# Post-norm residual step: normalised products moved from SBUF into PSUM, and GpSimd's weight-split work moved behind the norm

A Trainium2 kernel in raw Bass, reviewed for correctness before it was run.

## The reference

~~~python
import jax, jax.numpy as jnp
from jax import lax
import numpy as np
import math
D_MODEL = 1024
BATCH = 1
SEQ = 256
DEPTH = 2
N_MIXERS = 2
N_META = 16
N_HEADS = 16
QK_NOPE_DIM = 64
QK_ROPE_DIM = 32
QK_HEAD_DIM = QK_NOPE_DIM + QK_ROPE_DIM
V_HEAD_DIM = 64
Q_LORA_RANK = 384
KV_LORA_RANK = 256
ROPE_THETA = 10000.0
Q_BLOCK = 128
POOL_WINDOWS = (2, 4, 8, 16)
N_POOL_GROUPS = len(POOL_WINDOWS)
POOL_GROUP_DIM = D_MODEL // N_POOL_GROUPS
D_FF = 2816
CONV_WIDTH = 3
NORM_EPS = 1e-6
N_MLA_LAYERS = len(range(0, DEPTH, N_MIXERS))
N_POOL_LAYERS = DEPTH - N_MLA_LAYERS
def rmsnorm(x, g):
    xf = x.astype(jnp.float32)
    y = xf * lax.rsqrt(jnp.mean(xf * xf, axis=-1, keepdims=True) + NORM_EPS)
    return (y * g.astype(jnp.float32)).astype(x.dtype)
def rope_tables(length):
    inv = 1.0 / (ROPE_THETA ** (jnp.arange(0, QK_ROPE_DIM, 2, dtype=jnp.float32) / QK_ROPE_DIM))
    ang = jnp.arange(length, dtype=jnp.float32)[:, None] * inv[None, :]
    return jnp.cos(ang), jnp.sin(ang)
def apply_rope(x, cos, sin):
    xf = x.astype(jnp.float32)
    x1, x2 = jnp.split(xf, 2, axis=-1)
    c = cos[None, :, None, :]
    s = sin[None, :, None, :]
    return jnp.concatenate([x1 * c - x2 * s, x2 * c + x1 * s], axis=-1).astype(x.dtype)
def mla_mixer(h, w_dqkv, q_norm, w_uq, kv_norm, w_ukv, w_o, cos, sin):
    B, L, _ = h.shape
    a = h @ w_dqkv
    c_q, c_kv, k_rope = jnp.split(a, [Q_LORA_RANK, Q_LORA_RANK + KV_LORA_RANK], axis=-1)
    c_q = rmsnorm(c_q, q_norm)
    c_kv = rmsnorm(c_kv, kv_norm)
    q = (c_q @ w_uq).reshape(B, L, N_HEADS, QK_HEAD_DIM)
    q = jnp.concatenate([q[..., :QK_NOPE_DIM], apply_rope(q[..., QK_NOPE_DIM:], cos, sin)], axis=-1)
    kv = (c_kv @ w_ukv).reshape(B, L, N_HEADS, QK_NOPE_DIM + V_HEAD_DIM)
    k_nope, v = jnp.split(kv, [QK_NOPE_DIM], axis=-1)
    k_rope = apply_rope(k_rope[:, :, None, :], cos, sin)
    k = jnp.concatenate([k_nope, jnp.broadcast_to(k_rope, (B, L, N_HEADS, QK_ROPE_DIM))], axis=-1)
    scale = QK_HEAD_DIM ** -0.5
    outs = []
    for start in range(0, L, Q_BLOCK):
        end = start + Q_BLOCK
        qb = q[:, start:end]
        kb = k[:, :end]
        vb = v[:, :end]
        s = jnp.einsum('bqhd,bkhd->bhqk', qb, kb).astype(jnp.float32) * scale
        mask = jnp.arange(start, end)[:, None] >= jnp.arange(end)[None, :]
        s = jnp.where(mask[None, None], s, -jnp.inf)
        p = jax.nn.softmax(s, axis=-1).astype(vb.dtype)
        outs.append(jnp.einsum('bhqk,bkhd->bqhd', p, vb))
    o = jnp.concatenate(outs, axis=1).reshape(B, L, N_HEADS * V_HEAD_DIM)
    return o @ w_o
def pool_mixer(h, w_group, scale):
    B, L, D = h.shape
    hf = h.astype(jnp.float32).reshape(B, L, N_POOL_GROUPS, POOL_GROUP_DIM)
    csum = jnp.cumsum(hf, axis=1)
    t = jnp.arange(1, L + 1, dtype=jnp.float32)
    means = []
    for g, w in enumerate(POOL_WINDOWS):
        cg = csum[:, :, g, :]
        prev = jnp.pad(cg[:, :L - w], ((0, 0), (w, 0), (0, 0)))
        cnt = jnp.minimum(t, float(w))[None, :, None]
        means.append((cg - prev) / cnt)
    pooled = jnp.stack(means, axis=2)
    mixed = (pooled - hf).astype(h.dtype)
    y = jnp.einsum('blgc,gcd->blgd', mixed, w_group).reshape(B, L, D)
    return y * scale
def conv_ffn(h, w_up, conv_w, conv_b, w_down):
    L = h.shape[1]
    u = h @ w_up
    up = jnp.pad(u, ((0, 0), (CONV_WIDTH - 1, 0), (0, 0)))
    u = conv_b + sum(conv_w[j] * up[:, j:j + L] for j in range(CONV_WIDTH))
    gate, val = jnp.split(u, 2, axis=-1)
    return (jax.nn.silu(gate) * val) @ w_down
def first_inputs(seed: int = 0) -> dict:
    key = jax.random.key(seed)
    ks = jax.random.split(key, 24)
    f32 = jnp.float32
    def nrm(k, shape, fan_in):
        return jax.random.normal(k, shape, f32) * (fan_in ** -0.5)
    def gain(k, shape, s=0.05):
        return 1.0 + s * jax.random.normal(k, shape, f32)
    return {
        "x": jax.random.normal(ks[0], (BATCH, SEQ, D_MODEL), f32),
        "meta_tokens": jax.random.normal(ks[1], (N_META, D_MODEL), f32),
        "norm_mix_pre": gain(ks[2], (DEPTH, D_MODEL)),
        "norm_mix_post": gain(ks[3], (DEPTH, D_MODEL)),
        "norm_ffn_pre": gain(ks[4], (DEPTH, D_MODEL)),
        "norm_ffn_post": gain(ks[5], (DEPTH, D_MODEL)),
        "mla_w_dqkv": nrm(ks[6], (N_MLA_LAYERS, D_MODEL, Q_LORA_RANK + KV_LORA_RANK + QK_ROPE_DIM), D_MODEL),
        "mla_q_norm": gain(ks[7], (N_MLA_LAYERS, Q_LORA_RANK)),
        "mla_w_uq": nrm(ks[8], (N_MLA_LAYERS, Q_LORA_RANK, N_HEADS * QK_HEAD_DIM), Q_LORA_RANK),
        "mla_kv_norm": gain(ks[9], (N_MLA_LAYERS, KV_LORA_RANK)),
        "mla_w_ukv": nrm(ks[10], (N_MLA_LAYERS, KV_LORA_RANK, N_HEADS * (QK_NOPE_DIM + V_HEAD_DIM)), KV_LORA_RANK),
        "mla_w_o": nrm(ks[11], (N_MLA_LAYERS, N_HEADS * V_HEAD_DIM, D_MODEL), N_HEADS * V_HEAD_DIM),
        "pool_w_group": nrm(ks[12], (N_POOL_LAYERS, N_POOL_GROUPS, POOL_GROUP_DIM, POOL_GROUP_DIM), POOL_GROUP_DIM),
        "pool_scale": gain(ks[13], (N_POOL_LAYERS, D_MODEL), 0.1),
        "ffn_w_up": nrm(ks[14], (DEPTH, D_MODEL, 2 * D_FF), D_MODEL),
        "ffn_conv_w": nrm(ks[15], (DEPTH, CONV_WIDTH, 2 * D_FF), CONV_WIDTH),
        "ffn_conv_b": 0.01 * jax.random.normal(ks[16], (DEPTH, 2 * D_FF), f32),
        "ffn_w_down": nrm(ks[17], (DEPTH, D_FF, D_MODEL), D_FF),
    }
def first_block(x, meta_tokens, norm_mix_pre, norm_mix_post, norm_ffn_pre, norm_ffn_post,
              mla_w_dqkv, mla_q_norm, mla_w_uq, mla_kv_norm, mla_w_ukv, mla_w_o,
              pool_w_group, pool_scale, ffn_w_up, ffn_conv_w, ffn_conv_b, ffn_w_down):
    B, S, D = x.shape
    L = N_META + S
    L_pad = -(-L // Q_BLOCK) * Q_BLOCK
    meta = jnp.broadcast_to(meta_tokens.astype(x.dtype)[None], (B, N_META, D))
    h = jnp.concatenate([meta, x, jnp.zeros((B, L_pad - L, D), x.dtype)], axis=1)
    cos, sin = rope_tables(L_pad)
    for i in range(DEPTH):
        j = i // N_MIXERS
        a = rmsnorm(h, norm_mix_pre[i])
        if i % N_MIXERS == 0:
            m = mla_mixer(a, mla_w_dqkv[j], mla_q_norm[j], mla_w_uq[j], mla_kv_norm[j],
                          mla_w_ukv[j], mla_w_o[j], cos, sin)
        else:
            m = pool_mixer(a, pool_w_group[j], pool_scale[j])
        h = h + rmsnorm(m, norm_mix_post[i])
        f = conv_ffn(rmsnorm(h, norm_ffn_pre[i]), ffn_w_up[i], ffn_conv_w[i], ffn_conv_b[i], ffn_w_down[i])
        h = h + rmsnorm(f, norm_ffn_post[i])
    return h[:, N_META:L]
DEPTH_2 = 1
GLA_HEADS = 4
GLA_DK = 64
GLA_DV = 128
GLA_QK_DIM = GLA_HEADS * GLA_DK
GLA_V_DIM = GLA_HEADS * GLA_DV
GATE_RANK = 16
GATE_NORMALIZER = 16.0
CHUNK = 64
CONV_DIM = 512
IN_SPLITS = (GLA_QK_DIM, GLA_QK_DIM, GLA_V_DIM, GLA_V_DIM, GATE_RANK, CONV_DIM, CONV_DIM, CONV_DIM)
IN_DIM = sum(IN_SPLITS)
MIX_DIM = GLA_V_DIM + CONV_DIM
FFN_HIDDEN = int(math.ceil(8 * D_MODEL / 3 / 256) * 256)
PLE_DIM = 256
def _rmsnorm(x, g):
    xf = x.astype(jnp.float32)
    xf = xf * lax.rsqrt(jnp.mean(xf * xf, axis=-1, keepdims=True) + NORM_EPS)
    return (xf * g.astype(jnp.float32)).astype(x.dtype)
def _gla_chunked(q, k, v, log_a):
    b_, s_, h_, dk = q.shape
    dv = v.shape[-1]
    n = s_ // CHUNK
    def to_chunks(t):
        return t.reshape(b_, n, CHUNK, h_, t.shape[-1]).transpose(1, 0, 3, 2, 4)
    causal = jnp.tril(jnp.ones((CHUNK, CHUNK), dtype=bool))[:, :, None]
    def step(state, inp):
        qc, kc, vc, gc = inp
        bcum = jnp.cumsum(gc, axis=2)
        diff = bcum[:, :, :, None, :] - bcum[:, :, None, :, :]
        decay = jnp.where(causal, jnp.exp(jnp.where(causal, diff, 0.0)), 0.0)
        scores = jnp.einsum('bhtd,bhsd,bhtsd->bhts', qc, kc, decay)
        o_intra = jnp.einsum('bhts,bhsv->bhtv', scores, vc)
        o_inter = jnp.einsum('bhtd,bhdv->bhtv', qc * jnp.exp(bcum), state)
        b_last = bcum[:, :, -1, :]
        k_dec = kc * jnp.exp(b_last[:, :, None, :] - bcum)
        new_state = jnp.exp(b_last)[..., None] * state + jnp.einsum('bhsd,bhsv->bhdv', k_dec, vc)
        return new_state, o_intra + o_inter
    s0 = jnp.zeros((b_, h_, dk, dv), jnp.float32)
    _, o = lax.scan(step, s0, (to_chunks(q), to_chunks(k), to_chunks(v), to_chunks(log_a)))
    return o.transpose(1, 0, 3, 2, 4).reshape(b_, s_, h_, dv)
def _causal_depthwise_conv(u, w):
    return lax.conv_general_dilated(
        u, w[:, None, :].astype(u.dtype), window_strides=(1,),
        padding=[(CONV_WIDTH - 1, 0)],
        dimension_numbers=('NWC', 'WIO', 'NWC'),
        feature_group_count=u.shape[-1])
def second_inputs(seed: int = 0) -> dict:
    key = jax.random.key(seed)
    ks = jax.random.split(key, 20)
    nrm = lambda k, shape, scale: jax.random.normal(k, shape, jnp.float32) * scale
    gain = lambda k, shape: 1.0 + 0.05 * jax.random.normal(k, shape, jnp.float32)
    return {
        "x": nrm(ks[0], (BATCH, SEQ, D_MODEL), 1.0),
        "p": nrm(ks[1], (DEPTH_2, BATCH, SEQ, PLE_DIM), 1.0),
        "ln1_g": gain(ks[2], (DEPTH_2, D_MODEL)),
        "w_in": nrm(ks[3], (DEPTH_2, D_MODEL, IN_DIM), D_MODEL ** -0.5),
        "w_gate_up": nrm(ks[4], (DEPTH_2, GATE_RANK, GLA_QK_DIM), GATE_RANK ** -0.5),
        "b_gate": nrm(ks[5], (DEPTH_2, GLA_QK_DIM), 0.1),
        "conv_w": nrm(ks[6], (DEPTH_2, CONV_WIDTH, CONV_DIM), CONV_WIDTH ** -0.5),
        "gn_g": gain(ks[7], (DEPTH_2, GLA_DV)),
        "w_out": nrm(ks[8], (DEPTH_2, MIX_DIM, D_MODEL), MIX_DIM ** -0.5),
        "ln2_g": gain(ks[9], (DEPTH_2, D_MODEL)),
        "w_gate_upffn": nrm(ks[10], (DEPTH_2, D_MODEL, 2 * FFN_HIDDEN), D_MODEL ** -0.5),
        "w_down": nrm(ks[11], (DEPTH_2, FFN_HIDDEN, D_MODEL), FFN_HIDDEN ** -0.5),
        "ln3_g": gain(ks[12], (DEPTH_2, D_MODEL)),
        "w_ple_gate": nrm(ks[13], (DEPTH_2, D_MODEL, D_MODEL), D_MODEL ** -0.5),
        "w_ple_proj": nrm(ks[14], (DEPTH_2, PLE_DIM, D_MODEL), PLE_DIM ** -0.5),
        "lnf_g": gain(ks[15], (D_MODEL,)),
    }
def second_block(x, p, ln1_g, w_in, w_gate_up, b_gate, conv_w, gn_g, w_out, ln2_g,
              w_gate_upffn, w_down, ln3_g, w_ple_gate, w_ple_proj, lnf_g):
    b_, s_, _ = x.shape
    offsets = list(np.cumsum(IN_SPLITS)[:-1])
    h = x
    for i in range(DEPTH_2):
        u = _rmsnorm(h, ln1_g[i])
        proj = u @ w_in[i]
        q, k, v, g, g_lr, cb, cc, cx = jnp.split(proj, offsets, axis=-1)
        gate_logits = (g_lr @ w_gate_up[i] + b_gate[i]).astype(jnp.float32)
        log_a = jax.nn.log_sigmoid(gate_logits) / GATE_NORMALIZER
        qh = q.astype(jnp.float32).reshape(b_, s_, GLA_HEADS, GLA_DK) * (GLA_DK ** -0.5)
        kh = k.astype(jnp.float32).reshape(b_, s_, GLA_HEADS, GLA_DK)
        vh = v.astype(jnp.float32).reshape(b_, s_, GLA_HEADS, GLA_DV)
        ah = log_a.reshape(b_, s_, GLA_HEADS, GLA_DK)
        o = _gla_chunked(qh, kh, vh, ah).astype(x.dtype)
        gh = g.reshape(b_, s_, GLA_HEADS, GLA_DV)
        o = _rmsnorm(o, gn_g[i]) * jax.nn.silu(gh)
        o = o.reshape(b_, s_, GLA_V_DIM)
        y = cb * _causal_depthwise_conv(cc * cx, conv_w[i])
        mix = jnp.concatenate([o, y], axis=-1) @ w_out[i]
        h = h + mix
        u2 = _rmsnorm(h, ln2_g[i])
        a, bb = jnp.split(u2 @ w_gate_upffn[i], 2, axis=-1)
        h = h + (jax.nn.silu(a) * bb) @ w_down[i]
        u3 = _rmsnorm(h, ln3_g[i])
        gate = jax.nn.sigmoid(u3 @ w_ple_gate[i])
        h = h + gate * (p[i] @ w_ple_proj[i])
    return _rmsnorm(h, lnf_g)
def setup_inputs(seed=0):
    out = dict(first_inputs(seed))
    for name, value in second_inputs(seed + 1).items():
        if name != "x":
            out[name + "_2"] = value
    return out
def reference(
    x, meta_tokens, norm_mix_pre, norm_mix_post, norm_ffn_pre, norm_ffn_post, mla_w_dqkv,
    mla_q_norm, mla_w_uq, mla_kv_norm, mla_w_ukv, mla_w_o, pool_w_group, pool_scale, ffn_w_up,
    ffn_conv_w, ffn_conv_b, ffn_w_down, p_2, ln1_g_2, w_in_2, w_gate_up_2, b_gate_2, conv_w_2,
    gn_g_2, w_out_2, ln2_g_2, w_gate_upffn_2, w_down_2, ln3_g_2, w_ple_gate_2, w_ple_proj_2,
    lnf_g_2,
):
    x = first_block(
        x, meta_tokens, norm_mix_pre, norm_mix_post, norm_ffn_pre, norm_ffn_post, mla_w_dqkv,
        mla_q_norm, mla_w_uq, mla_kv_norm, mla_w_ukv, mla_w_o, pool_w_group, pool_scale,
        ffn_w_up, ffn_conv_w, ffn_conv_b, ffn_w_down,
    )
    return second_block(
        x, p_2, ln1_g_2, w_in_2, w_gate_up_2, b_gate_2, conv_w_2, gn_g_2, w_out_2, ln2_g_2,
        w_gate_upffn_2, w_down_2, ln3_g_2, w_ple_gate_2, w_ple_proj_2, lnf_g_2,
    )
_drawn_inputs = setup_inputs
def setup_inputs(seed=0):
    import zlib
    import numpy as np
    out = dict(_drawn_inputs(seed))
    spreads = {}
    factors = {'ffn_conv_b': 4.541, 'b_gate_2': 7.221, 'gn_g_2': 7.096, 'ln2_g_2': 3.187, 'ln3_g_2': 8.0}
    for name, (base, spread) in spreads.items():
        noise = np.random.default_rng([zlib.crc32(name.encode()), seed]).standard_normal(out[name].shape)
        drawn = base * np.exp(spread * noise) if base else spread * noise
        out[name] = __import__('jax').numpy.asarray(drawn.astype(out[name].dtype))
    for name, factor in factors.items():
        out[name] = (out[name] * factor).astype(out[name].dtype)
    return out
~~~

## The kernel before

This version passed the check below.

Parts that the change does not touch are left out, as marked.

~~~python
from contextlib import ExitStack
import numpy as np
import concourse.bass as bass
from concourse import mybir
F32 = mybir.dt.float32
F32R = mybir.dt.float32r
I32 = mybir.dt.int32
ALU = mybir.AluOpType
ACT = mybir.ActivationFunctionType
AX = mybir.AxisListType.X
LOOPED = ("e", "fpost0", "fpost1")
P = 128
D = 1024
DC = D // P
META, SEQ = 16, 256
T1 = META + SEQ
HISTORY = 2
FF = 2816
FC = FF // P
NH, NOPE, ROPE, VD = 16, 64, 32, 64
QR, KVR = 384, 256
QC, KC = QR // P, KVR // P
TQ = 96
QT = [(0, 96), (96, 96), (192, 80)]
TT = [(0, P), (P, P), (2 * P, T1 - 2 * P)]
WIN_AT = [0, T1, T1 + (T1 - P)]
WIN = T1 + (T1 - P) + (T1 - 2 * P)
PTOFF = [0, T1, T1 + 176]
SCALE = float(NOPE + ROPE) ** -0.5
EPS = 1e-6
WINDOWS = (2, 4, 8, 16)
GH, GDK, GDV = 4, 64, 128
FAR, DIAGONAL = 7, 8
LEVEL_ORDER = [DIAGONAL] + list(range(8))
FIRST_LEVEL = LEVEL_ORDER[0]
LEVEL_BEFORE = {b: a for a, b in zip(LEVEL_ORDER, LEVEL_ORDER[1:])}
SLOT = 24 * P
NORM_BANK, R_BANK = 6, 7
GUESS, GUESS_A, GUESS_B = 0x5F1FFFF9, 0.703952253, 2.38924456
FACTOR = -GUESS_A * 3.0 / 8.0
PIECES = DC // 2
OVER_D, OVER_Q, OVER_KV, OVER_HEAD = range(4)
MEAN_OF = (D, QR, KVR, GDV)
PCOLS = {}
# ... lines 45 to 50 left out
NPAR = _place([("mix_pre0", 8), ("mix_pre1", 8), ("mix_post0", 8), ("mix_post1", 8),
# ... lines 52 to 56 left out
STREAM = [
# ... lines 58 to 60 left out
    ("up0", FC, 16, 2, "v"), ("down0", DC, 22, 1, "a"),
    ("pool", 1, 16, 2 * len(TT) + 8, "a"),
    ("up1", FC, 16, 2, "v"), ("down1", DC, 22, 1, "a"),
    ("gin_a", 1, 24, 3, "v"), ("gin_k", 1, 16, 2, "v"), ("gin_v", 2, 16, 2, "a"),
# ... lines 65 to 70 left out
FIRST_UNIT, FIRST_BLOCK, UNITS, BLOCKS = {}, {}, [], []
for _name, _units, _tiles, _blocks, _eng in STREAM:
    FIRST_UNIT[_name], FIRST_BLOCK[_name] = len(UNITS), len(BLOCKS)
    for _u in range(_units):
        _n = len(UNITS)
        for _b in range(_blocks):
            BLOCKS.append(dict(unit=_n, eng=_eng, bank=(3 * (_n % 2) + _b) % 6,
                               freed=1 + sum(1 for x in BLOCKS if x["eng"] == _eng)))
        UNITS.append(dict(name=_name, u=_u, tiles=_tiles, first=len(BLOCKS) - _blocks, blocks=_blocks))
BY_NAME = {s[0]: s for s in STREAM}
# ... lines 81 to 102 left out
def program(nc, dram, marks, final):
    ctx = ExitStack()
    with ctx:
        def sb(name, shape, dt=F32, stack=None):
            return (stack or ctx).enter_context(nc.sbuf_tensor(name, shape, dt))
        def sem(name):
            return ctx.enter_context(nc.semaphore(name))
        step_sems = {e: sem(f"{e}_steps") for e in ("vector", "scalar", "pool", "tensor")}
        def done(name, i=None):
            engine, n, loop = marks.get(name, ("scalar", 1, None))
# ... lines 113 to 153 left out
        Q = sb("q_heads", [96, NH, T1], stack=mla)
        K = sb("k_heads", [96, NH, T1], stack=mla)
        V = sb("v_tokens", [96, 3, D], stack=mla)
# ... lines 157 to 171 left out
        PT = sb("probs_t", [96, 2, 528], stack=att)
# ... lines 173 to 191 left out
        bank = [ctx.enter_context(nc.psum_tensor(f"bank{b}", [P, 512], F32)) for b in range(8)]
# ... lines 193 to 201 left out
        def _(sp):
# ... lines 203 to 211 left out
            for name, units, tiles, _, _ in STREAM:
# ... lines 213 to 235 left out
                if name == "down1":
                    sp.wait_ge(products, through(FIRST_UNIT["pool"]))
                    sp.dma_start(lmask[:, :, :], dram["lmask"]).then_inc(tables_in, 16)
                    sp.dma_start(wgu[:, :], dram["wgu"]).then_inc(tables_in, 16)
# ... lines 240 to 261 left out
        def _(pe):
            S = Steps("tensor", step_sems["tensor"], marks)
# ... lines 264 to 279 left out
            def unit(n, T, xs, chunk_ready=None, middle=None, i=None, order=None):
                U = UNITS[n]
# ... lines 282 to 297 left out
            def blocks_in_turn(n, T, operands, kc):
                U = UNITS[n]
# ... lines 300 to 308 left out
            def norm_sums(name, after, squares, last_chunk=False, over_what=None):
                n, sums = len(squares), bank[NORM_BANK]
                what = over_what or [OVER_D] * n
                pe.wait_ge(*done(after))
# ... lines 313 to 324 left out
            def norm_rows(name, outs):
                pe.wait_ge(*done(f"{name} inverse"))
                for c, out in enumerate(outs):
                    last = nc.tensor.matmul(out, ny[:, c:c + 1].to_broadcast([P, P]), row_ident[:, 0:out.shape[1]],
# ... lines 329 to 340 left out
            def ffn_up(l, T, sums_name):
                n0 = FIRST_UNIT[f"up{l}"]
                us = (uh, ul)
                unit(n0, T, us, u_ready(sums_name))
                norm_sums(sums_name, f"{sums_name} acc {DC - 2}", squares(0, T), True)
                unit(n0 + 1, T, us, None, lambda: norm_rows(sums_name, token_rows(R_BANK, T)))
                with pe.Fori(0, (FC - 2) // 2) as i:
                    for k in range(2):
                        unit(n0 + 2 + k, T, us, i=i)
            def ffn_down(l, T):
                n0 = FIRST_UNIT[f"down{l}"]
                def x_ready(j):
                    k, i = up_place(j + 1 if l < 2 else j)
                    pe.wait_ge(*done(f"x high {l} {k}", i))
                    pe.wait_ge(*done(f"x low {l} {k}", i))
                unit(n0, T, (xh, xl), x_ready)
                unit(n0 + 1, T, (xh, xl))
                with pe.Fori(0, (DC - 2) // 2) as i:
                    for k in range(2):
                        unit(n0 + 2 + k, T, (xh, xl), i=i)
            pe.wait_ge(*done("constants"))
            n = FIRST_UNIT["dq"]
            def piece_ready(k):
# ... lines 364 to 369 left out
                u_ready("a0")(k)
            unit(n, T1, (uh, ul), piece_ready)
            norm_sums("a0", f"a0 acc {DC - 2}", squares(0, T1), True)
            unit(n + 1, T1, (uh, ul), None, lambda: norm_rows("a0", token_rows(R_BANK, T1)))
            unit(n + 2, T1, (uh, ul), None,
                 lambda: norm_sums("c", "kv squares", squares(0, T1) + squares(1, T1),
                                   over_what=[OVER_Q] * 3 + [OVER_KV] * 3))
            norm_rows("c", token_rows(R_BANK, T1) + token_rows(NORM_BANK, T1, P))
            for k in range(QC):
                u_ready("c")(k)
# ... lines 380 to 402 left out
            for s in range(-1, NH + 2):
                if s + 1 < NH:
                    g = s + 1
                    X, Y = bank[g % 2], bank[2 + g % 2]
# ... lines 407 to 442 left out
            for u in range(4):
                unit(n + u, T1, (uh, ul), att_ready if u == 0 else None)
            norm_sums("post0", f"post0 acc {DC - 2}", squares(0, T1), True)
            norm_rows("post0", token_rows(R_BANK, T1))
            ffn_up(0, T1, "f0")
            ffn_down(0, T1)
            norm_sums("fpost0", f"fpost0 acc {DC - 2}", squares(0, T1), True)
            norm_rows("fpost0", token_rows(R_BANK, T1))
            n = FIRST_UNIT["pool"]
            first = UNITS[n]["first"]
            parts_ready(n)
# ... lines 454 to 471 left out
            for c in range(DC):
# ... lines 473 to 480 left out
                last.then_inc(products, 1)
            norm_sums("post1", f"post1 acc {DC - 2}", squares(0, T1), True)
            norm_rows("post1", token_rows(R_BANK, T1))
            ffn_up(1, SEQ + HISTORY, "f1")
            ffn_down(1, SEQ)
            norm_sums("fpost1", f"fpost1 acc {DC - 2}", squares(0, SEQ), True)
            norm_rows("fpost1", token_rows(R_BANK, SEQ))
            def level(l):
                if l == DIAGONAL:
# ... lines 490 to 510 left out
            T = SEQ
            us = (uh, ul)
            unit(n, T, us, u_ready("g"))
            norm_sums("g", f"g acc {DC - 2}", squares(0, T), True)
            unit(n + 1, T, us, None, lambda: norm_rows("g", token_rows(R_BANK, T)))
            pe.wait_ge(freed["v"], BLOCKS[FIRST_BLOCK["gin_a"]]["freed"])
            pe.wait_ge(tables_in, 16 * 7)
# ... lines 518 to 554 left out
            level(LEVEL_ORDER[0])
            unit(FIRST_UNIT["gin_g"], T, us)
            level(LEVEL_ORDER[1])
            unit(FIRST_UNIT["gin_g"] + 1, T, us, None, lambda: level(LEVEL_ORDER[2]))
            level(LEVEL_ORDER[3])
            unit(FIRST_UNIT["gin_c"], T, us, None, lambda: level(LEVEL_ORDER[4]))
            level(LEVEL_ORDER[5])
            unit(FIRST_UNIT["gin_c"] + 1, T, us, None, lambda: level(LEVEL_ORDER[6]))
            level(LEVEL_ORDER[7])
            unit(FIRST_UNIT["gin_c"] + 2, T, us, None, lambda: level(LEVEL_ORDER[8]))
            gla_out()
            unit(FIRST_UNIT["gin_c"] + 3, T, us, None, gla_norm_sums)
            gla_norm_rows()
            def mix_ready(k):
# ... lines 569 to 571 left out
            for u in range(4):
                unit(FIRST_UNIT["wout"] + u, T, (xh, xl), mix_ready if u == 0 else None,
                     order=(4, 5, 6, 0, 1, 2, 3, 7) if u == 0 else None)
            for k in range(2):
# ... lines 576 to 580 left out
            n = FIRST_UNIT["pgate"]
            unit(n, T, us, u_ready("e"))
            norm_sums("e", f"e acc {DC - 2}", squares(0, T), True)
            unit(n + 1, T, us, None, lambda: norm_rows("e", token_rows(R_BANK, T)))
            unit(n + 2, T, us)
            unit(n + 3, T, us)
            norm_sums("out", f"out acc {DC - 2}", squares(0, T), True)
            norm_rows("out", token_rows(R_BANK, T))
        @block.scalar
        def _(act):
            S = Steps("scalar", step_sems["scalar"], marks)
# ... lines 592 to 623 left out
            def post(name, c, n, b, gain, k=None, i=None, stride=0, scale=None):
                T = SEQ if name == "fpost1" else T1
# ... lines 626 to 637 left out
            def ffn_up(l, T, conv, skip=0):
# ... lines 639 to 643 left out
                def turn(j, place, before):
                    k, i = place
                    n = n0 + (j if i is None else 2 + int(k[1]))
                    U = UNITS[n]
# ... lines 648 to 650 left out
                    if conv:
                        if before is not None:
                            act.wait_ge(*done(f"x full {l} {k}", i))
                        for hf in range(2):
                            B = BLOCKS[U["first"] + hf]
# ... lines 656 to 666 left out
                def silu(n, i, k):
                    B = BLOCKS[UNITS[n]["first"]]
# ... lines 669 to 730 left out
            for s in range(NH + 4):
# ... lines 732 to 740 left out
                if s < NH:
                    act.wait_ge(*done(f"neg max {s}"))
                    X, Y = bank[s % 2], bank[2 + s % 2]
# ... lines 744 to 753 left out
            for u in range(4):
                n = FIRST_UNIT["wo"] + u
                for b in range(2):
                    post("post0", 2 * u + b, n, FIRST_BLOCK["wo"] + 2 * u + b, "mix_post0")
                high(n + 2)
            for c in range(DC):
# ... lines 760 to 767 left out
            for half in range(2):
                for t, (t0, nt_) in enumerate(TT):
                    b = FIRST_BLOCK["pool"] + half * len(TT) + t
                    block_done(b)
                    nc.scalar.activation(pz[0:nt_, t, half * 512:(half + 1) * 512], bank[BLOCKS[b]["bank"]][0:nt_, :],
                                         ACT.Copy, scale=nr[0:nt_, t:t + 1]).then_inc(freed["a"], 1)
            act.wait_ge(*done("pool gains"))
            n = FIRST_UNIT["pool"]
            for b in range(8):
                post("post1", b, n, FIRST_BLOCK["pool"] + 2 * len(TT) + b, psg[:, b:b + 1], scale=pcol("pool_scale", b))
            high(n + 2)
            for c in range(DC):
# ... lines 780 to 783 left out
            T = SEQ
# ... lines 785 to 802 left out
            def level_exps(l):
                B = 1 << l
# ... lines 805 to 888 left out
        @block.vector
        def _(dve):
            S = Steps("vector", step_sems["vector"], marks)
            def low(n, i=None, first=None, middle=None):
                cols, split = vector_cols(n), 0
                if first:
                    split = first_half(n)
                    dve.wait_ge(*done(first, i))
                    nc.vector.tensor_tensor(wl[n % 2][:, 0:split], raw[n % 2][:, 0:split],
                                            wh[n % 2][:, 0:split].bitcast(F32), ALU.subtract).then_inc(*S.step())
                if middle:
                    middle()
                dve.wait_ge(high_parts, n + 1 if i is None else 2 * i + (n + 1))
                nc.vector.tensor_tensor(wl[n % 2][:, split:cols], raw[n % 2][:, split:cols],
                                        wh[n % 2][:, split:cols].bitcast(F32), ALU.subtract).then_inc(low_parts_v, 1)
            def block_done(b, i=None, stride=0):
                dve.wait_ge(products, b + 1 if i is None else i * stride + (b + 1))
            def u_low(name, c, T, t0, gain, k=None, i=None):
                label = c if k is None else k
                dve.wait_ge(*done(f"{name} u high {label}", i))
                nc.vector.scalar_tensor_tensor(ul[:, c, 0:T], h[:, c, t0:t0 + T], pcol(gain, c),
                                               uh[:, c, 0:T].bitcast(F32), ALU.mult, ALU.subtract)\
                    .then_inc(*S.step(f"{name} u low {label}"))
            def norm(name, n):
                dve.wait_ge(*done(f"{name} sums"))
                x, t, y = bank[NORM_BANK][:, 0:n], nt[:, 0:n], ny[:, 0:n]
                nc.vector.tensor_scalar(t.bitcast(I32), x.bitcast(I32), 1, None, ALU.arith_shift_right)\
                    .then_inc(*S.step())
                dve.wait_ge(*S.now())
                nc.vector.tensor_scalar(y.bitcast(I32), t.bitcast(I32), -1.0, float(GUESS), ALU.mult, ALU.add)\
                    .then_inc(*S.step())
                dve.wait_ge(*S.now())
                nc.vector.tensor_tensor(t, y, y, ALU.mult).then_inc(*S.step())
                dve.wait_ge(*S.now())
                nc.vector.tensor_tensor(t, x, t, ALU.mult).then_inc(*S.step())
                dve.wait_ge(*S.now())
                nc.vector.scalar_tensor_tensor(y, t, -GUESS_B, y, ALU.add, ALU.mult).then_inc(*S.step())
                dve.wait_ge(*S.now())
                nc.vector.tensor_tensor(t, y, y, ALU.mult).then_inc(*S.step())
                dve.wait_ge(*S.now())
                nc.vector.scalar_tensor_tensor(t, x, GUESS_A * GUESS_A, t, ALU.mult, ALU.mult).then_inc(*S.step())
                dve.wait_ge(*S.now())
                nc.vector.scalar_tensor_tensor(t, t, -10.0 / 3.0, t, ALU.add, ALU.mult).then_inc(*S.step())
                dve.wait_ge(*S.now())
                nc.vector.scalar_tensor_tensor(y, t, 5.0, y, ALU.add, ALU.mult).then_inc(*S.step(f"{name} inverse"))
                if name in ("a1", "g"):
                    dve.wait_ge(*S.now())
                    nc.vector.tensor_scalar(nr[:, 0:n], y, FACTOR, None, ALU.mult).then_inc(*S.step(f"{name} 1/rms"))
            def tiles_of(T):
                return -(-T // P)
            def keep_rows(name, T):
                dve.wait_ge(*done(f"{name} rows"))
                nc.vector.tensor_copy(rows[:, 0:T], bank[R_BANK][:, 0:T]).then_inc(*S.step())
                dve.wait_ge(*S.now())
            def scaled(out, b, sem_and_1, T, i=None, stride=0):
                block_done(b, i, stride)
                nc.vector.tensor_tensor(out, bank[BLOCKS[b]["bank"]][:, 0:T], rows[:, 0:T], ALU.mult)\
                    .then_inc(*sem_and_1)
            def freed_wait(b, i=None):
                dve.wait_ge(freed["v"], BLOCKS[b]["freed"] if i is None else 4 * i + BLOCKS[b]["freed"])
            def add_post(name, nxt, gain, T, t0, unit):
                Tm = SEQ if name == "fpost1" else T1
                norm(name, tiles_of(Tm))
                low(unit)
                dve.wait_ge(*done(f"{name} rows"))
                def scale(c):
                    nc.vector.tensor_tensor(m[:, c, 0:Tm], m[:, c, 0:Tm], bank[R_BANK][:, 0:Tm], ALU.mult)\
                        .then_inc(*S.step(f"{name} normed {c}"))
                scale(0)
                for c in range(DC + 1):
                    if c == 1:
                        u_low(nxt, 0, T, t0, gain)
                    if c < DC:
                        dve.wait_ge(*done(f"{name} normed {c}"))
                        nc.vector.tensor_tensor(h[:, c, T1 - Tm:T1], h[:, c, T1 - Tm:T1], m[:, c, 0:Tm], ALU.add)\
                            .then_inc(*S.step(f"{nxt} h {c}"))
                    if c + 1 < DC:
                        scale(c + 1)
                    if c > 1:
                        u_low(nxt, c - 1, T, t0, gain)
            def ffn_up(l, T, conv, name, skip=0):
                n0, T_in = FIRST_UNIT[f"up{l}"], T + skip
                norm(name, tiles_of(T_in))
                low(n0 + 2, None, f"first high {l} 0")
                keep_rows(name, T_in)
                def x_full(place, of):
                    k, i = place
                    dve.wait_ge(*done(f"silu {l} {of[0]}", of[1]))
                    dve.wait_ge(*S.now())
                    value = cv[:, 1, 0:T] if conv else ur[:, 1, 2:2 + T]
                    nc.vector.tensor_tensor(xf[:, 0:T], cv[:, 0, 0:T], value, ALU.mult)\
                        .then_inc(*S.step(f"x full {l} {k}"))
                def x_low(place, j):
                    k, i = place
                    dve.wait_ge(*done(f"x high {l} {k}", i))
                    nc.vector.tensor_tensor(xl[:, j, 0:T], xf[:, 0:T], xh[:, j, 0:T].bitcast(F32), ALU.subtract)\
                        .then_inc(*S.step(f"x low {l} {k}"))
                def turn(j, place, before):
                    k, i = place
                    n = n0 + (j if i is None else 2 + int(k[1]))
                    b = UNITS[n]["first"]
                    dve.wait_ge(*S.now())
                    scaled(ur[:, 0, 2:2 + T_in], b, (freed["v"], 1), T_in, i, 4)
                    scaled(ur[:, 1, 2:2 + T_in], b + 1, (freed["v"], 1), T_in, i, 4)
                    if conv:
                        if before is not None:
                            x_full(place, before)
                        if k != 0:
                            low(n + 2, i, f"first high {l} {k}")
                        for tap in (1, 0):
                            for hf in range(2):
                                if tap == 1:
                                    dve.wait_ge(*done(f"tap 2 {l} {hf} {k}", i))
                                elif hf == 0:
                                    dve.wait_ge(*S.now())
                                nc.vector.scalar_tensor_tensor(
                                    cv[:, hf, 0:T], ur[:, hf, skip + tap:skip + tap + T], pcol(f"cw{l}", (tap * 2 + hf) * FC + j),
                                    cv[:, hf, 0:T], ALU.mult, ALU.add).then_inc(*S.step(f"taps {l} {hf} {k}"))
                        if before is not None:
                            x_low(place, j - 1)
                    else:
                        def full():
                            freed_wait(b + 1, i)
                            x_full(place, place)
                        if k == 0:
                            full()
                        else:
                            low(n + 2, i, f"first high {l} {k}", full)
                        x_low(place, j)
                up_turns(dve, S, l, turn)
                if conv:
                    x_full(up_place(FC), up_place(FC - 1))
                    x_low(up_place(FC), FC - 1)
            def ffn_down_lows(l):
                n0 = FIRST_UNIT[f"down{l}"]
                with dve.Fori(0, (DC - 2) // 2) as i:
                    for k in range(2):
                        low(n0 + k + 2, i)
                low(n0 + DC)
            nc.vector.memset(ones[:, :], 1.0).then_inc(*S.step())
# ... lines 1029 to 1050 left out
            nc.vector.tensor_tensor(psg[:, :], pcol("pool_scale", 0, 8), pcol("mix_post1", 0, 8), ALU.mult)\
                .then_inc(*S.step("pool gains"))
            for hf in range(2):
                nc.vector.tensor_tensor(ropeR[:, hf, :], rope[:, hf, :], rows[:, :], ALU.mult).then_inc(*S.step())
# ... lines 1055 to 1059 left out
            for j in range(QC + KC + 1):
                if j < QC + KC:
                    r = bank[R_BANK][:, 0:T1] if j < QC else bank[NORM_BANK][:, P:P + T1]
                    nc.vector.tensor_tensor(m[:, j, :], m[:, j, :], r, ALU.mult).then_inc(*S.step(f"latent {j}"))
                if j >= 1:
# ... lines 1065 to 1075 left out
            freed_wait(b + 1)
            nc.vector.tensor_tensor(kr[:, :], kr[:, :], rb[:, :], ALU.add).then_inc(*S.step("k rope full"))
            low(4)
            low(5)
            for q4 in range(4):
# ... lines 1081 to 1088 left out
                for j in range(4):
                    part = slice(32 * j, 32 * j + 32)
                    nc.vector.tensor_tensor(Q[64:96, 4 * q4 + j, :], ra[part, :], rb[part, :], ALU.add)\
                        .then_inc(*S.step())
            low(6)
# ... lines 1094 to 1101 left out
            for s in range(NH + 4):
                if s == 3:
                    low(FIRST_UNIT["wo"] + 1)
                if s < NH:
                    X, Y, p = bank[s % 2], bank[2 + s % 2], s % 2
                    dve.wait_ge(*done(f"scores {s}"))
                    dv = X[0:96, 0:384].rearrange("q (a b) -> q a b", a=2)[:, :, 0:96]
                    nc.vector.tensor_tensor(dv, dv, cmask[:, :].unsqueeze(1).to_broadcast([96, 2, 96]), ALU.add)\
                        .then_inc(*S.step())
                    nc.vector.tensor_tensor(Y[0:80, 192:T1], Y[0:80, 192:T1], cmask[0:80, 0:80], ALU.add)\
                        .then_inc(*S.step())
                    dve.wait_ge(*S.now())
# ... lines 1114 to 1141 left out
            for u in range(3):
                low(FIRST_UNIT["wo"] + u + 2)
            add_post("post0", "f0", "ffn_pre0", T1, 0, FIRST_UNIT["wo"] + 5)
            ffn_up(0, T1, True, "f0")
            ffn_down_lows(0)
            add_post("fpost0", "a1", "mix_pre1", T1, 0, FIRST_UNIT["down0"] + DC + 1)
            norm("a1", tiles_of(T1))
            add_post("post1", "f1", "ffn_pre1", SEQ + HISTORY, META - HISTORY, FIRST_UNIT["pool"] + 2)
            ffn_up(1, SEQ, True, "f1", HISTORY)
            ffn_down_lows(1)
            T = SEQ
# ... lines 1153 to 1167 left out
            for pair in range(2):
                nc.vector.tensor_scalar(pre[:, pair * T:(pair + 1) * T], bank[6][:, pair * T:(pair + 1) * T],
                                        pcol("b_gate", pair), None, ALU.add).then_inc(*S.step())
            dve.wait_ge(*S.now())
            nc.vector.scalar_tensor_tensor(eq[:, :], pre[:, :], -1.0, pre[:, :], ALU.mult, ALU.min)\
# ... lines 1173 to 1183 left out
            def level_operands(l):
                B = 1 << l
# ... lines 1186 to 1192 left out
                if l < FAR:
                    nb_ = 2 * SEQ // (2 * B)
                    total = lambda side: v(pre, side)[:, :, B - 1:B].to_broadcast([P, nb_, B])
                    nc.vector.tensor_tensor(v(suf, 0), v(suf, 0), total(1), ALU.add).then_inc(*S.step())
                    dve.wait_ge(*S.now())
                    nc.vector.tensor_tensor(v(pre, 1), v(pre, 1), total(0), ALU.add)\
                        .then_inc(*S.step(f"level {l + 1} sums"))
            def level_kept(l):
# ... lines 1201 to 1221 left out
            def conv_y(j):
                dve.wait_ge(*done(f"conv tap 2 {j}"))
                for tap in (1, 0):
                    nc.vector.scalar_tensor_tensor(cv[:, 0, 0:T], ur[:, 0, tap:tap + T], pcol("conv2", 4 * tap + j),
                                                   cv[:, 0, 0:T], ALU.mult, ALU.add).then_inc(*S.step())
                    dve.wait_ge(*S.now())
                freed_wait(FIRST_BLOCK["gin_c"] + 3 * j + 2)
# ... lines 1229 to 1284 left out
            def add_block(c, b, i=None, stride=0):
                block_done(b, i, stride)
                nc.vector.tensor_tensor(h[:, c, META:T1], h[:, c, META:T1], bank[BLOCKS[b]["bank"]][:, 0:T], ALU.add)\
                    .then_inc(freed["v"], 1)
            for u in range(4):
# ... lines 1290 to 1305 left out
                    add_block(2 * i + k, b0 + k, i, 2)
                    low(n0 + k + 2, i)
                    u_low("e", 2 * i + k, T, META, "ln3", k, i)
                S.leave((DC - 2) // 2)
            for c in range(DC - 2, DC):
                add_block(c, b0 + c)
                low(n0 + c + 2)
                u_low("e", c, T, META, "ln3")
            norm("e", tiles_of(T))
            low(FIRST_UNIT["pgate"] + 2)
            keep_rows("e", T)
            for u in range(4):
                n = FIRST_UNIT["pgate"] + u
                for b in range(2):
                    scaled(cv[:, b, 0:T], FIRST_BLOCK["pgate"] + 2 * u + b, (freed["v"], 1), T)
                if u == 1:
                    low(n + 2)
                for b in range(2):
                    c = 2 * u + b
                    dve.wait_ge(*done(f"ple gate {c}"))
                    nc.vector.tensor_tensor(cv[:, b, 0:T], cv[:, b, 0:T], m[:, c, 0:T], ALU.mult).then_inc(*S.step())
                    dve.wait_ge(*S.now())
                    nc.vector.tensor_tensor(h[:, c, META:T1], h[:, c, META:T1], cv[:, b, 0:T], ALU.add)\
                        .then_inc(*S.step(f"out h {c}"))
                dve.wait_ge(*S.now())
            norm("out", tiles_of(T))
            dve.wait_ge(*done("out rows"))
            for c in range(DC):
                nc.vector.scalar_tensor_tensor(m[:, c, 0:T], h[:, c, META:T1], pcol("lnf", c), bank[R_BANK][:, 0:T],
                                               ALU.mult, ALU.mult).then_inc(*S.step(f"final {c}"))
        @block.gpsimd
        def _(pool):
            S = Steps("pool", step_sems["pool"], marks)
            def low(n, i=None):
                at = slice(vector_cols(n), UNITS[n]["tiles"] * P)
                pool.wait_ge(high_parts, n + 1 if i is None else 2 * i + (n + 1))
                nc.gpsimd.tensor_tensor(wl[n % 2][:, at], raw[n % 2][:, at], wh[n % 2][:, at].bitcast(F32),
                                        ALU.subtract).then_inc(low_parts_g, 1)
            def clear(after, T=T1):
                pool.wait_ge(*done(f"{after} sums"))
                nc.gpsimd.memset(acc[:, 0, 0:T], 0.0).then_inc(*S.step())
            def add_square(name, c, T, ready, a=0, k=None):
                label = c if k is None else k
                pool.wait_ge(*ready)
                pool.wait_ge(*S.now())
                step = S.step(f"{name} acc {label}")
                nc.gpsimd.tensor_tensor(acc[:, a, 0:T], acc[:, a, 0:T], sq[:, label % 2, 0:T], ALU.add).then_inc(*step)
            def up_lows(l):
                n0 = FIRST_UNIT[f"up{l}"]
                with pool.Fori(0, (FC - 2) // 2) as i:
                    for k in range(2):
                        low(n0 + k + 2, i)
                for j in range(FC - 2, FC):
                    low(n0 + j + 2)
            def down(l, T):
                n0, b0, name = FIRST_UNIT[f"down{l}"], FIRST_BLOCK[f"down{l}"], f"fpost{l}"
                with pool.Fori(0, (DC - 2) // 2) as i:
                    S.enter(f"down{l}", i)
                    for k in range(2):
                        add_square(name, 2 * i + k, T, done(f"{name} sq {k}", i), k=k)
                        low(n0 + k + 2, i)
                    S.leave((DC - 2) // 2)
                for c in range(DC - 2, DC):
                    if c < DC - 1:
                        add_square(name, c, T, done(f"{name} sq {c}"))
                    low(n0 + c + 2)
            pool.wait_ge(*done("constants"))
            for c in range(DC - 1):
                add_square("a0", c, T1, done(f"a0 sq {c}"))
            low(0)
            low(1)
            clear("a0")
            low(2)
            for j in range(QC + KC):
                pool.wait_ge(*done(f"latent sq {j}"))
                pool.wait_ge(*S.now())
                step = S.step("kv squares" if j == QC + KC - 1 else f"latent acc {j}")
                a = 0 if j < QC else 1
                nc.gpsimd.tensor_tensor(acc[:, a, 0:T1], acc[:, a, 0:T1], sq[:, j % 2, 0:T1], ALU.add).then_inc(*step)
            for n in range(3, 9):
                low(n)
            clear("c")
            for u in range(4):
                for c in range(2 * u, min(2 * u + 2, DC - 1)):
                    add_square("post0", c, T1, done(f"post0 sq {c}"))
                low(FIRST_UNIT["wo"] + u + 2)
            clear("post0")
            for c in range(DC - 1):
                add_square("f0", c, T1, done(f"f0 sq {c}"))
            up_lows(0)
            clear("f0")
            down(0, T1)
            clear("fpost0")
            for c in range(DC - 1):
                add_square("a1", c, T1, done(f"a1 sq {c}"))
            clear("a1")
            for b in range(DC - 1):
                add_square("post1", b, T1, done(f"post1 sq {b}"))
            low(FIRST_UNIT["pool"] + 2)
            clear("post1")
            for c in range(DC - 1):
                add_square("f1", c, SEQ + HISTORY, done(f"f1 sq {c}"))
            up_lows(1)
            clear("f1")
            down(1, SEQ)
            T = SEQ
            clear("fpost1")
            for c in range(DC - 1):
                add_square("g", c, T, done(f"g sq {c}"))
            for n in range(FIRST_UNIT["gin_a"] + 2, FIRST_UNIT["gin_c"] + 6):
                low(n)
            clear("g")
            for u in range(4):
                low(FIRST_UNIT["wout"] + u + 2)
                for c in range(2 * u, min(2 * u + 2, DC - 1)):
                    add_square("f2", c, T, done(f"f2 sq {c}"))
            low(FIRST_UNIT["pproj"] + 2)
            up_lows(2)
            clear("f2")
            n0 = FIRST_UNIT["down2"]
            with pool.Fori(0, (DC - 2) // 2) as i:
                S.enter("down2", i)
                for k in range(2):
                    low(n0 + k + 2, i)
                    add_square("e", 2 * i + k, T, done(f"e sq {k}", i), k=k)
                S.leave((DC - 2) // 2)
            for c in range(DC - 2, DC):
                low(n0 + c + 2)
                if c < DC - 1:
                    add_square("e", c, T, done(f"e sq {c}"))
            low(FIRST_UNIT["pgate"] + 2)
            low(FIRST_UNIT["pgate"] + 3)
            clear("e")
            for c in range(DC - 1):
                add_square("out", c, T, done(f"out sq {c}"))
def _tiles(w, nb, order="kb"):
    kc, units = w.shape[0] // P, w.shape[1] // (nb * P)
    return np.ascontiguousarray(w.reshape(kc, P, units, nb * P).transpose(2, 1, 0, 3)).reshape(units, P, kc * nb * P)
def _columns(v):
    return np.ascontiguousarray(v.reshape(-1, P).T)
def _layout(x):
    f = lambda name: np.asarray(x[name])
    a = {}
    h0 = np.concatenate([f("meta_tokens"), f("x")[0]], axis=0)
    a["h0"] = np.ascontiguousarray(h0.T.reshape(DC, P, T1).transpose(1, 0, 2))
    a["p_t"] = np.ascontiguousarray(f("p_2")[0, 0].T.reshape(2, P, SEQ).transpose(1, 0, 2))
    a["wgu"] = f("w_gate_up_2")[0]
    dqkv = f("mla_w_dqkv")[0]
    a["w_dq"] = _tiles(dqkv[:, 0:QR], 3)
    a["w_dkv"] = _tiles(dqkv[:, QR:QR + KVR], 2)
    krope = np.arange(QR + KVR, QR + KVR + ROPE)
    swap = np.r_[ROPE // 2:ROPE, 0:ROPE // 2]
    a["w_dkr"] = _tiles(dqkv[:, np.r_[np.tile(krope, 4), np.tile(krope[swap], 4)]], 2)
    uq = f("mla_w_uq")[0]
    qd = NOPE + ROPE
    a["w_uqn"] = _tiles(uq[:, np.concatenate([np.arange(NOPE) + i * qd for i in range(NH)])], 8)
    cols = []
    for q4 in range(4):
        for part in (np.arange(ROPE), swap):
            cols += [NOPE + part + i * qd for i in range(4 * q4, 4 * q4 + 4)]
    a["w_uqr"] = _tiles(uq[:, np.concatenate(cols)], 8)
    ukv = f("mla_w_ukv")[0]
    a["w_uk"] = _tiles(ukv[:, np.concatenate([np.arange(NOPE) + i * (NOPE + VD) for i in range(NH)])], 8)
    a["w_uv"] = _tiles(ukv[:, np.concatenate([NOPE + np.arange(VD) + i * (NOPE + VD) for i in range(NH)])], 8)
# ... lines 1470 to 1478 left out
    a["w_gin_a"] = _tiles(gin[:, np.r_[np.tile(np.arange(o[4], o[5]), 8), o[0]:o[1]]], 3)
# ... lines 1480 to 1501 left out
    a["rope"] = np.ascontiguousarray(np.stack([np.tile(cos, (8, 1)), np.tile(np.concatenate([-sin, sin]), (4, 1))], axis=1)
# ... lines 1503 to 1518 left out
def kernel(**inputs):
# ... lines 1520 to 1523 left out
    for final in (False, True):
        nc = bacc.Bacc("TRN2", target_bir_lowering=False, num_devices=1)
        dram = {name: nc.dram_tensor(f"{name}_dram", a.shape, mybir.dt.from_np(a.dtype), kind="ExternalInput").ap()
                for name, a in arrays.items()}
        dram["out"] = nc.dram_tensor("out_dram", (P, DC, SEQ), F32, kind="ExternalOutput").ap()
# ... lines 1529 to 1533 left out
~~~

## The change

In `add_post`, the product of the sublayer output and its token norm no longer goes back into `m` in SBUF. It alternates between free columns of the norm bank and a spare PSUM bank, so neither the multiply nor the add into `h` has two SBUF inputs, and the Vector engine should stop competing with GpSimd for the shared SBUF read port. GpSimd's next weight-low subtraction now waits for the inverse root, so that it does not slow the short serial chain in `norm`. The arithmetic is meant to be unchanged.

~~~diff
--- before.py
+++ after.py
@@ -950,18 +950,20 @@
                 Tm = SEQ if name == "fpost1" else T1
                 norm(name, tiles_of(Tm))
                 low(unit)
                 dve.wait_ge(*done(f"{name} rows"))
+                spare = 3 * ((unit + 1) % 2) + 2
+                normed = bank[NORM_BANK][:, 64:64 + Tm], bank[spare][:, 0:Tm]
                 def scale(c):
-                    nc.vector.tensor_tensor(m[:, c, 0:Tm], m[:, c, 0:Tm], bank[R_BANK][:, 0:Tm], ALU.mult)\
+                    nc.vector.tensor_tensor(normed[c % 2], m[:, c, 0:Tm], bank[R_BANK][:, 0:Tm], ALU.mult)\
                         .then_inc(*S.step(f"{name} normed {c}"))
                 scale(0)
                 for c in range(DC + 1):
                     if c == 1:
                         u_low(nxt, 0, T, t0, gain)
                     if c < DC:
                         dve.wait_ge(*done(f"{name} normed {c}"))
-                        nc.vector.tensor_tensor(h[:, c, T1 - Tm:T1], h[:, c, T1 - Tm:T1], m[:, c, 0:Tm], ALU.add)\
+                        nc.vector.tensor_tensor(h[:, c, T1 - Tm:T1], h[:, c, T1 - Tm:T1], normed[c % 2], ALU.add)\
                             .then_inc(*S.step(f"{nxt} h {c}"))
                     if c + 1 < DC:
                         scale(c + 1)
                     if c > 1:
@@ -1367,8 +1369,10 @@
                     S.leave((DC - 2) // 2)
                 for c in range(DC - 2, DC):
                     if c < DC - 1:
                         add_square(name, c, T, done(f"{name} sq {c}"))
+                    else:
+                        pool.wait_ge(*done(f"{name} inverse"))
                     low(n0 + c + 2)
             pool.wait_ge(*done("constants"))
             for c in range(DC - 1):
                 add_square("a0", c, T1, done(f"a0 sq {c}"))
@@ -1387,8 +1391,10 @@
             clear("c")
             for u in range(4):
                 for c in range(2 * u, min(2 * u + 2, DC - 1)):
                     add_square("post0", c, T1, done(f"post0 sq {c}"))
+                if u == 3:
+                    pool.wait_ge(*done("post0 inverse"))
                 low(FIRST_UNIT["wo"] + u + 2)
             clear("post0")
             for c in range(DC - 1):
                 add_square("f0", c, T1, done(f"f0 sq {c}"))
@@ -1400,8 +1406,9 @@
                 add_square("a1", c, T1, done(f"a1 sq {c}"))
             clear("a1")
             for b in range(DC - 1):
                 add_square("post1", b, T1, done(f"post1 sq {b}"))
+            pool.wait_ge(*done("post1 inverse"))
             low(FIRST_UNIT["pool"] + 2)
             clear("post1")
             for c in range(DC - 1):
                 add_square("f1", c, SEQ + HISTORY, done(f"f1 sq {c}"))
~~~

## The check

The check is the build for the chip, then a run in the instruction-level simulator with its race detector on. The run must end, and the outputs must be finite and agree with the reference within bounds. The ways it can end:

A. it passes
B. a data race: two accesses to the same memory (SBUF, PSUM or DRAM) that nothing orders, a PSUM bank conflict among them
C. a semaphore race: a wait that different increments can meet, or an increment or clear that is not ordered with a wait and can change what the wait sees
D. deadlock or hang: instructions wait on each other for ever, whether the build finds the cycle, the simulator stops, or the run times out
E. NaN or inf turns up in an output or on the way
F. wrong values: finite, but they differ from the reference by more than the check allows
G. a read of memory that was never written or still holds another tile's data, or an access out of bounds
H. the build refuses the kernel: no space, an operand or instruction that the hardware rules do not allow, or a check of the builder such as low-precision accumulation
I. the chip stops the program with an error

## The review, before the run

**Operand rules (safe).** `scale` reads `m` (SBUF) and `bank[R_BANK]` (PSUM). The `h` add reads `h` and one PSUM tile. Each has one PSUM tensor input, which the Trainium skill's PSUM page allows, and the fp32 writes meet the 4-byte rule. Columns 64 to 64+272 = 336 fit a 512-column bank.

**Ping-pong on the Vector engine (safe).** `scale(c+2)` overwrites what `h c` read. Before it is issued, the engine waits for `normed c+1`. That step is counted after `h c`, so the read is complete.

**Norm bank (safe).** `norm` reads columns 0:n before `scale(0)`. The next PE write to bank 6 is the next `norm_sums`. It waits for `acc 6`, which follows `sq 6` and so `h 6`, the last reader of `normed[0]`.

**New GpSimd waits (safe).** In `down`, the wait for `{name} inverse` comes after `acc 6` and `low(n0+8)`. PE needs lows only through `n0+7` plus `acc 6` to produce the sums. In the `post0` and `post1` paths `acc 6` also precedes the wait. The Vector engine already runs its own share, `low(unit)`, after `norm`. There is no cycle, and waits add no step counts.

**Spare bank (least trusted).** `spare = 3 * ((unit + 1) % 2) + 2`. A block's bank is `(3 * (_n % 2) + _b) % 6`. The `unit` passed in is the one after the next phase's first unit, because `low(unit)` follows lows already done for the first. So `(unit + 1) % 2` is the parity of the next phase's first unit, and the spare is that unit's third bank.

- post0: `wo` = 7, unit 12, spare 5. `up0` starts at 11 with two blocks (banks 3, 4), then 0, 1. Free.
- post1: unit 43, spare 2. `up1` starts at 42 with banks 0, 1, then 3, 4. Free.
- fpost1: the unit must be `down1` + 9 = 73, since `ffn_down_lows` ends at `n0 + DC`. The spare is 2. `("gin_a", 1, 24, 3, "v")` is unit 72 with three blocks in banks 0, 1, 2. The spare is the bank of its third block, columns 0:256, exactly the columns of `normed[1]`.
- fpost0: unit 42, spare 5. `pool` is unit 41, with blocks in banks 3, 4, 5, 0, 1, 2 and so on. Bank 5 is its third block (first half, third token tile), which needs only the first four chunks.

PE starts `gin_a` with `unit(n, T, us, u_ready("g"))`, which waits chunk by chunk. `u_low(nxt, 0)` is issued at c = 1. After it the Vector engine still writes bank 2 in `scale(3)`, `scale(5)` and `scale(7)`, and reads it for `h 3`, `h 5` and `h 7`.

If `unit` loops over chunks outside and blocks inside, PE writes bank 2 once chunk 0 is ready, and nothing orders that with `scale(3)`. A per-chunk callback, the chunk-major weight layout and the separate `blocks_in_turn` all point to that loop. The `freed` semaphores count only streamed blocks and know nothing of `normed`. The products would also overwrite partial sums.

The pool phase has the same exposure. Chunk 3's `u_low` comes before `scale(7)`, so a bank-5 matmul after chunk 3 is unordered with that write.

Both cases close if PE waits for all eight chunks before touching the third block. The bodies of `unit` and of the pool loop are not shown, so this remains open. `3 * (unit % 2) + 2` would have missed `gin_a` altogether.

**Earlier users of the spare banks (safe).** The attention and pool blocks there were evacuated before the last square that feeds `{name} sums`.

**Numerics and uninitialised reads (safe).** The fp32 product and add are the same, and each normed tile is fully written before it is read.

Chances: A 19%, B 70%, C 1%, D 2%, E 1%, F 5%, G 1%, H 1%, I 0%.

Forecast: B

## The result

The version failed with a data race.

~~~text
PsumBankConflict: PSUM bank conflict (core 0): PE WRITE(bank5) and the earlier DVE READ(bank5) both use PSUM bank 5, partitions 0-31, and nothing orders them: the earlier instruction is DVE instruction #601 and engine PE is only synchronized with DVE instructions through #600. Two engines may not access one 2048-byte PSUM bank within the same 32-partition quadrant at the same time, reads included and whether or not their bytes overlap (here partitions 0-127 on DVE and 0-15 on PE): the bank is one single-ported RAM per partition and the hardware does not arbitrate. On trn2 the NEFF runs to completion and NRT reports TRAINIUM_NC_ERROR_TYPE_PSUM_COLLISION (NRT_EXEC_COMPLETED_WITH_ERR, code 1004), a colliding read can return corrupted data and a colliding Activation or DVE write is mostly dropped; measured for every pairing of a PE write, an Activation read or write and a DVE read or write in one block, clean across quadrants and across banks. Order the two with a semaphore wait, or put them on different banks. (neuron-cc's scheduler fences such pairs, in a pass concourse does not run; Tile serializes the accesses to each PSUM bank.)
Prior Instruction I-7070 : DVE TensorTensor wait:S[vector_steps]>=491 out=[dt.float32@h_set+1360:[[2176, 128], [1, 272]]] in=[dt.float32@h_set+1360:[[2176, 128], [1, 272]], dt.float32@bank5_set:[[512, 128], [1, 272]]] op=AluOpType.add  update:S[vector_steps]++1
Current Instruction I-2094 :  PE Matmult wait:S[freed_v]>=21 out=[dt.float32@bank5_set:[[512, 16], [1, 256]]] in=[dt.float32r@w_high1_set:[[3072, 128], [1, 256]], dt.float32r@u_high_set+256:[[2176, 128], [1, 16]]] start_tensor_calc=True stop_tensor_calc=False tile_size=(128, 32) tile_position=(0, 0) 
~~~

## The repair

A later version passed the same check. Against the failing version:

~~~diff
--- before.py
+++ after.py
@@ -945,19 +945,19 @@
                 nc.vector.tensor_tensor(out, bank[BLOCKS[b]["bank"]][:, 0:T], rows[:, 0:T], ALU.mult)\
                     .then_inc(*sem_and_1)
             def freed_wait(b, i=None):
                 dve.wait_ge(freed["v"], BLOCKS[b]["freed"] if i is None else 4 * i + BLOCKS[b]["freed"])
             def add_post(name, nxt, gain, T, t0, unit):
                 Tm = SEQ if name == "fpost1" else T1
                 norm(name, tiles_of(Tm))
                 low(unit)
                 dve.wait_ge(*done(f"{name} rows"))
-                spare = 3 * ((unit + 1) % 2) + 2
+                spare = 3 * (unit % 2) + 2
                 normed = bank[NORM_BANK][:, 64:64 + Tm], bank[spare][:, 0:Tm]
                 def scale(c):
                     nc.vector.tensor_tensor(normed[c % 2], m[:, c, 0:Tm], bank[R_BANK][:, 0:Tm], ALU.mult)\
                         .then_inc(*S.step(f"{name} normed {c}"))
                 scale(0)
                 for c in range(DC + 1):
                     if c == 1:
                         u_low(nxt, 0, T, t0, gain)
                     if c < DC:
~~~

## Why

**The lines.** The fault comes from `spare = 3 * ((unit + 1) % 2) + 2` together with `normed = bank[NORM_BANK][:, 64:64 + Tm], bank[spare][:, 0:Tm]`. In the call that failed they lend `add_post` a PSUM bank that the next phase of the weight stream also uses.

**Which call.** The DVE instruction adds into `h_set+1360`. One chunk of `h` holds 272 columns, and 1360 / 272 = 5, so this is `h` chunk 5, which reads `normed[1]`. PE reads `w_high1` and writes 16 partitions. The third token tile of `T1` has 272 - 256 = 16 tokens, and `u_high_set+256` is chunk 0 of that tile. This is the pool phase, so the call is `add_post("fpost0", "a1", ...)`.

**The bank.** GpSimd runs `for n in range(3, 9)` and goes on at `FIRST_UNIT["wo"] + u + 2`, so `wo` starts at unit 7. Counting on gives `up0` 11, `down0` 33 and `pool` 41. The argument `FIRST_UNIT["down0"] + DC + 1` is 42, so the spare is 3 * (43 % 2) + 2 = 5. With `bank=(3 * (_n % 2) + _b) % 6`, the pool blocks lie in banks 3, 4, 5, 0, 1, 2 and onward. Bank 5 is the third block: first half, third token tile.

**The order.** The loop in `add_post` issues `h 4`, `scale(5)`, `u_low 3`, `h 5`, `scale(6)`, `u_low 4`, `h 6`, `scale(7)`, `u_low 5`, `h 7`. The first 512 pool columns cover two groups, that is chunks 0 to 3. PE therefore reaches bank 5 with the Vector engine known only as far as `u_low 3`, the instruction just before `h 5`. This fits the message: the read is #601 and PE is synchronized through #600. The matmul's printed wait on `freed_v` does not help, because the releases that it counts come before `add_post`, which never increments `freed["v"]`.

The same matmul is also unordered with `scale(7)`, which writes bank 5, and with `h 7`, which reads it. The bytes overlap too: partitions 0-15, columns 0-255. PE could overwrite a product before it is added, and `scale(7)` could overwrite pool sums.

**The repair.** `spare = 3 * (unit % 2) + 2` is its only change. For `fpost0` it gives bank 2, which the pool phase first uses in its sixth block: second half, third token tile. That half needs chunks 4 to 7. The failing run shows PE synchronized through all four chunks of the first half when it begins that half's third tile. If the second half runs the same way, its third tile begins after `u_low 7`, which follows `h 7`. The race is then removed, and the later version passed.

For `post0` the spare becomes 2 and for `post1` 5. Neither is among the banks 0, 1, 3 and 4 that the two-block `up` units use.

**Unrelated lines.** The three `pool.wait_ge` additions and the norm-bank half of `normed` stay in the passing version.

**Not settled.** With the failing formula, `fpost1` (taking its unit as 73) shared bank 2 with the third block of `gin_a`. The run reported the pool phase's conflict, so whether that pair would also race was not run. The repair gives `fpost1` bank 5, which neither `gin_a` nor the two-block unit after it uses.

## On a chip

Yes. The tool message and the PSUM page of the Trainium skill both state that the hardware does not arbitrate two engines on one bank and quadrant: the run ends with status 1004, colliding reads can return wrong data, and colliding VectorE writes are mostly dropped. The code adds that the bytes overlap, so the `h` residual or the pool sums could be wrong even where the two accesses do not meet in the same cycle.

## The review in hindsight

The forecast was right, and so was the mechanism. The step that decided it was computing the spare bank for each call and setting it beside the block table: "Bank 5 is its third block (first half, third token tile), which needs only the first four chunks." The tool reported exactly that block, with PE synchronized only through the fourth chunk.

Two points were incomplete rather than wrong. The review put `gin_a` first and called the pool phase the same exposure, but the reported conflict was in the pool phase, which comes earlier in the program.

It also named only `scale(7)` as the unordered access there: "Chunk 3's `u_low` comes before `scale(7)`, so a bank-5 matmul after chunk 3 is unordered with that write." The loop order shows `h 5`, a read of the same bank, directly after `u_low 3`. That read was the first exposed access and the one in the message. Writing out the Vector engine's sequence after `u_low 3` would have shown it. The list for `gin_a` has the same gap: `h 1`, which also reads the spare bank, is issued after `u_low` of chunk 0.

Its remark that `3 * (unit % 2) + 2` would have missed `gin_a` altogether names the formula the repair uses.

## What to carry to other kernels

When a phase borrows a PSUM bank that a later phase owns, compute the bank number for every caller and compare it with all the blocks of the next phase, not only those of its two-block units. Then find the last borrowed access, read or write, and check that the new owner's first write waits for that access to complete, by its own increment or, for example, by that of a later compute instruction on the same engine. A wait for one chunk's operand covers nothing that the producer issued after that chunk, and a release count covers nothing that its engine issued after the release it counts. Reads count as well: two engines in one bank and quadrant at the same time collide, reads included, whether or not their bytes overlap.
